# A change to a kernel

A Trainium2 kernel in raw Bass. Each change is traced through the code before it is run; then its result is given, and at the end why.

## The inputs

From the reference program:

~~~python
D_MODEL = 1024
BATCH = 1
SEQ = 256
DEPTH = 1
PLE_DIM = 256
EPS = 1e-6
GLA_HEADS = 4
GLA_DK = D_MODEL // 2 // GLA_HEADS
GLA_DV = D_MODEL // GLA_HEADS
GLA_RANK = 16
GLA_TAU = 16.0
GLA_CHUNK = 64
GLA_QK_W = GLA_HEADS * GLA_DK
GLA_V_W = GLA_HEADS * GLA_DV
ATT_GROUPS = ((128, 1), (512, 4), (2048, 16))
ATT_HEADS_PER_GROUP = 4
ATT_HEAD_DIM = 128
N_ATT_GROUPS = len(ATT_GROUPS)
N_ATT_HEADS = N_ATT_GROUPS * ATT_HEADS_PER_GROUP
ATT_W = ATT_HEADS_PER_GROUP * ATT_HEAD_DIM
ATT_BLOCK = 128
REL_BUCKETS = 32
REL_MAX_DIST = 2048
D_FF = 4 * D_MODEL
NEG_INF = -1e30
SPLIT_SIZES = (GLA_QK_W, GLA_QK_W, GLA_V_W, GLA_V_W, GLA_RANK,
               N_ATT_GROUPS * 3 * ATT_W, 2 * D_MODEL)
IN_COLS = sum(SPLIT_SIZES)
DEPTH_2 = 2
CHUNK = 64
N_MIXERS = 2
N_CONV_LAYERS = (DEPTH_2 + 1) // 2
N_MLA_LAYERS = DEPTH_2 // 2
D_FF_2 = 2816
FFN_RES_WEIGHT = 0.5
CONV_WIDTH = 31
N_HEADS = 8
QK_NOPE = 128
QK_ROPE = 64
V_HEAD = 128
Q_LORA = 512
KV_LORA = 256
Q_BLOCK = 128
def setup_inputs(seed=0):
    out = dict(first_inputs(seed))
    for name, value in second_inputs(seed + 1).items():
        if name != "x":
            out[name + "_2"] = value
    return out
def setup_inputs(seed=0):
    import zlib
    import numpy as np
    out = dict(_drawn_inputs(seed))
    spreads = {}
    factors = {'ln1': 3.483,
     'b_a': 3.555,
     'gla_gn': 7.559,
     'ln2': 3.054,
     'ln3': 54.508,
     'ffn_norm1_2': 5.117,
     'mix_norm_2': 4.343,
     'ffn_norm2_2': 5.973,
     'conv_norm_2': 4.15,
     'mla_q_norm_2': 8.0,
     'mla_kv_norm_2': 8.0,
     'final_norm_2': 8.084}
    for name, (base, spread) in spreads.items():
        noise = np.random.default_rng([zlib.crc32(name.encode()), seed]).standard_normal(out[name].shape)
        drawn = base * np.exp(spread * noise) if base else spread * noise
        out[name] = __import__('jax').numpy.asarray(drawn.astype(out[name].dtype))
    for name, factor in factors.items():
        out[name] = (out[name] * factor).astype(out[name].dtype)
    return out
~~~

## The kernel

This version passes the check below. Parts that the changes do not touch are left out, as marked.

~~~python
from contextlib import ExitStack
import numpy as np
import concourse.bass as bass
from concourse import mybir
F32 = mybir.dt.float32
F32R = mybir.dt.float32r
BF16 = mybir.dt.bfloat16
I32 = mybir.dt.int32
ACT = mybir.ActivationFunctionType
ALU = mybir.AluOpType
AX_X = mybir.AxisListType.X
P = 128
D = 1024
T = 256
NT = T // P
NC = D // P
# ... lines 17 to 20 left out
REST_AHEAD = 4
PLE = 256
GLA_H, GLA_DK, GLA_DV, GLA_RANK, GLA_CHUNK = 4, 128, 256, 16, 64
GLA_QK, GLA_V = GLA_H * GLA_DK, GLA_H * GLA_DV
ATT_GROUPS = ((128, 1), (512, 4), (2048, 16))
ATT_G, ATT_H, HD = 3, 4, 128
# ... lines 27 to 31 left out
MLA_H, NOPE, ROPE, VH, Q_LORA, KV_LORA = 8, 128, 64, 128, 512, 256
MLA_CHUNK = 64
ROPE_THETA = 10000.0
BIAS_N = 384
SHIFTED = T + CONV_W - 1
COL_HA = 2 * GLA_QK + 2 * GLA_V
# ... lines 38 to 46 left out
GAIN_N = _n
COPIES = [(h, q) for h in range(4) for q in range(4)]
# ... lines 49 to 60 stand in the diff
    out = np.zeros((REL_BUCKETS + 1, ATT_G, BIAS_N), np.float32)
    exact = REL_BUCKETS // 2
# ... lines 63 to 74 left out
    half = ROPE // 2
# ... lines 76 to 87 left out
    def __init__(self, name, src, groups, kns, moving, evac, layout="F", width=W, loop=None):
        self.name, self.src, self.groups, self.kns = name, src, groups, kns
        self.moving, self.evac, self.layout, self.width, self.loop = moving, evac, layout, width, loop
# ... lines 91 to 103 left out
def program(nc, a, out):
    with ExitStack() as ctx:
        def sb(name, shape, dt=F32):
            return ctx.enter_context(nc.sbuf_tensor(name, shape, dt))
        def sem(name):
            return ctx.enter_context(nc.semaphore(name))
# ... lines 110 to 112 left out
        parts = sb("parts", [P, 32, 2, T], F32R)
# ... lines 114 to 117 left out
        xa = sb("xa", [P, NC, 2, T], F32R)
# ... lines 119 to 123 left out
        work = sb("work", [P, 5, T])
        t2, gated = work[:, 0:2, :], work[:, 2:4, :]
        sq = sb("sq", [P, 2, 2, T])
        gained = sb("gained", [P, 2, T])
        acc = sb("acc", [P, 2, T])
        root = sb("root", [P, T])
        rstd = sb("rstd", [P, T])
        rstd2 = sb("rstd2", [P, T])
        root_tok = sb("root_tok", [P, NT])
        half_tok = sb("half_tok", [P, NT])
        sum_tok = sb("sum_tok", [P, NT, 4])
        rstd_tok = sb("rstd_tok", [P, NT])
# ... lines 136 to 142 stand in the diff
        ropec = sb("ropec", [P, 1 + P])
        cos = sb("cos", [P, T])
        sin = sb("sin", [P, T])
        consts = sb("consts", [P, 3])
        gain_both = sb("gain_both", [P, NC])
        gain_sq = sb("gain_sq", [P, NC])
        blast = sb("blast", [P, 16])
        mask = sb("mask", [1, 2, P], BF16)
# ... lines 151 to 158 stand in the diff
        dw_rows = sbias[:, 0, 0, :]
        relrow = t1[0:REL_BUCKETS + 1, 0, 0:ATT_G * ATT_H]
# ... lines 161 to 163 left out
        ps = ctx.enter_context(nc.psum_tensor("ps", [P, 2, 2, 512], F32))
        misc = ctx.enter_context(nc.psum_tensor("misc", [P, 4, 512], F32))
# ... lines 166 to 170 left out
        def flat(u, n=1):
            return plain[:, u:u + n, :].rearrange("p a b -> p (a b)")
# ... lines 173 to 175 left out
        def rows(ap):
            return ap.rearrange("(k p) n -> p k n", p=P)
# ... lines 178 to 183 left out
        def wide(ap, at, n):
            v = rows(ap)
            return lambda g, k, m: [(0, n, v[:, k:k + m, at:at + n])]
# ... lines 187 to 190 left out
        w_in = a["w_in"][0]
        K8 = [4, 4]
        K22 = [3, 3, 3, 3, 3, 3, 2, 2]
        K32 = [4] * 8
        def from_xa(k):
            return xa[:, k, :, :]
        def from_parts(c):
            return lambda k: parts[:, c + k, :, :]
# ... lines 199 to 205 stand in the diff
        for g in (2, 0, 1):
            at, (uq, uk, uv) = COL_ATT + g * 3 * ATT_W, ATT_AT[g]
# ... lines 208 to 213 left out
        for kind, g in (("gla", 0), ("gla", 1), ("att", 0), ("gla", 2), ("att", 1), ("gla", 3), ("att", 2), ("att", 3)):
# ... lines 215 to 223 left out
        for kind, g in (("pg", 0), ("pg", 1), ("pp", 0), ("pp", 1), ("pg", 2), ("pp", 2), ("pg", 3), ("pp", 3)):
# ... lines 225 to 237 left out
        pw1 = a["conv_w_pw1_2"][0]
# ... lines 239 to 255 left out
        by = {p.name: p for p in phases}
        blocks, nblk, ngrp, ngate, nkept, nlow = [], 0, 0, 0, 0, 0
        GATES = {"func": 1, "swiglu": 0.5, "glu": 0.5}
# ... lines 259 to 265 stand in the diff
            blocks += [(p, g, j) for g in range(p.groups) for j in range(len(p.kns))]
        moving, made = {}, 0
# ... lines 268 to 275 left out
        for p in phases:
            p.ready = moving[source.get(p.name, p.name if p.name in moving else "w_in")]
# ... lines 278 to 284 stand in the diff
            sums += n
            new_x_at[name] = told
# ... lines 287 to 296 stand in the diff
        def conv_out(i, c):
            return conv_last if (i, c) == (3, 1) else misc[:, i, c * T:(c + 1) * T]
# ... lines 299 to 306 left out
        def conv_taps(c):
            tq = taps[:, c // 4 * P:(c // 4 + 1) * P].rearrange("p (m g) -> p m g", m=8)
            return tq[:, :, 4 * (c % 4):4 * (c % 4) + 4].unsqueeze(3).to_broadcast([P, 8, 4, 32])
# ... lines 310 to 315 stand in the diff
        def softmax_places(ng, par):
            n, par = ng * P, par % 3
# ... lines 318 to 329 left out
        s_setup = sem("s_setup")
        s_x = sem("s_x")
# ... lines 332 to 354 left out
        ready = sem("ready")
        gate_in = sem("gate_in")
        gate_out = sem("gate_out")
        new_x = sem("new_x")
        squared = sem("squared")
        summed = sem("summed")
        norm_sum = sem("norm_sum")
        norm_root = sem("norm_root")
        norm_read = sem("norm_read")
        kept = sem("kept")
# ... lines 365 to 370 stand in the diff
        actq = sem("actq")
        pool = sem("pool")
        s_pe = sem("s_pe")
        s_dv = sem("s_dv")
        s_ac = sem("s_ac")
        order = {"pe": {}, "dv": {}, "ac": {}}
        def name_steps(engine, names):
            for n in names:
                order[engine][n] = len(order[engine]) + 1
# ... lines 380 to 396 stand in the diff
        def pe_did(e, n):
            e.wait_ge(s_pe, order["pe"][n])
        def dv_did(e, n):
            e.wait_ge(s_dv, order["dv"][n])
        def ac_did(e, n):
            e.wait_ge(s_ac, order["ac"][n])
        def locate(s):
            return blocks[s]
# ... lines 405 to 446 left out
        def _(pe):
            mm = nc.tensor.matmul
            def product_group(p, g, i, per, first, part=None):
                bank = (p.group0 + g) % 2
# ... lines 451 to 458 stand in the diff
                    slot = s % RING
# ... lines 460 to 466 left out
                    def high(kk, c, end):
                        mov, w, wh, _, mh, _ = operands(kk, c)
# ... lines 469 to 500 left out
                    else:
                        pe.wait_ge(lo_done, lin(s + 1, RING if i is not None else 0, i))
                        for kk, c in places:
# ... lines 504 to 510 left out
                            _, _, wh, wl, mh, ml = operands(kk, c)
                            terms = [(wh, mh), (wh, ml), (wl, mh)] if F else [(mh, wh), (ml, wh), (mh, wl)]
                            for n, (still, moves) in enumerate(terms):
                                last = mm(ps[:, bank, c, 0:T], still, moves, start=st and n == 0, stop=en and n == 2,
                                          skip_group_check=True)
# ... lines 516 to 525 stand in the diff
                    pe.wait_ge(val_done, by["pw1"].group0 + 7)
                    pe.wait_ge(summed, q + 3)
                for c in range(1 if early else 2):
                    if not early and c == 0:
                        pe.wait_ge(half_squared, 1)
                    if not early and c == 1:
                        pe.wait_ge(squared, q + 4)
                    last = mm(conv_ss, ones[:, :], acc[:, 0, :] if early else sq[:, (q + 3) % 2, c, :],
                              start=early, stop=not early and c == 1, skip_group_check=True)
                if not early:
                    last.then_inc(norm_sum, 1)
            def norm_sum_step(name):
                q, n = pairs[name]
                pe.wait_ge(summed, q + n)
                if norms[name] >= 1:
                    pe.wait_ge(norm_root, norms[name])
                mm(misc[:, 3, 0:T], ones[:, :], acc[:, 0, :], start=True, stop=True,
                   skip_group_check=True).then_inc(norm_sum, 1)
# ... lines 544 to 552 stand in the diff
                    for t in range(NT):
                        k = 2 * q + c
                        last = transpose_to(misc[:, q, c * T + t * P:c * T + (t + 1) * P],
# ... lines 556 to 577 stand in the diff
                              start=True, stop=True)
# ... lines 579 to 588 stand in the diff
                    dv_did(pe, "log")
# ... lines 590 to 594 left out
                    last.then_inc(s_pe, 1)
# ... lines 596 to 649 left out
            def attend(name, step, ng, qk, value, masked=False, par=0):
                l0, l1, p0, p1, _ = softmax_places(ng, par)
                if step == "qk":
# ... lines 653 to 662 left out
                    for t in range(0 if masked else NT):
                        for g in range(ng):
                            o = o1[:, g * T:(g + 1) * T] if t else o0[:, g * P:(g + 1) * P]
                            q, k = qk(g)[0]
                            last = mm(o, q[:, t * P:(t + 1) * P], k[:, 0:(t + 1) * P], start=True, stop=True,
                                      skip_group_check=True)
                        if t == 0:
                            last.then_inc(s_pe, 1)
                    last.then_inc(s_pe, 1)
                if step == "pT":
# ... lines 673 to 676 left out
                            last = transpose_to(o[:, n * P:(n + 1) * P], l[:, n * P:(n + 1) * P])
                    last.then_inc(s_pe, 1)
                if step == "pv":
                    ac_did(pe, f"{name}.pT")
                    o = misc[:, 3, 0:T] if ng > 1 else ps[:, 0, par % 2, 0:T]
                    for g in range(ng):
                        mm(o[:, 0:P], value(g, 0), p0[:, g * P:(g + 1) * P], start=(g == 0), stop=False,
                           skip_group_check=True)
                    for g in range(ng):
                        for t in range(NT):
# ... lines 687 to 689 left out
                    last.then_inc(s_pe, 1)
            def att_head(h, step):
                if step == "qk":
                    if h == 0:
                        pe.wait_ge(kept, by["att_v1"].kept0 + 2)
# ... lines 695 to 746 left out
            for p in phases:
                for groups, turns in p.segments():
# ... lines 749 to 753 left out
                    for g in groups:
# ... lines 755 to 759 left out
                        if p.name == "uq_rope" and g == 0:
# ... lines 761 to 767 stand in the diff
                        if p.name == "ffn1_up0" and g == 18:
# ... lines 769 to 777 stand in the diff
                        if (p.name == "gates" and g % 2 == 0 and g) or p.name == "y_gla0":
# ... lines 779 to 781 left out
                        if p.name == "mlp2" and g == 0:
# ... lines 783 to 787 left out
                            last.then_inc(s_pe, 1)
                        if p.name == "w_pg3":
# ... lines 790 to 792 left out
                            last.then_inc(s_pe, 1)
                        if p.name == "pw1" and g in (3, 5, 7):
                            conv_pair(g // 2 - 1)
                if p.name == "pw1":
                    conv_pair(3)
                    conv_sum(True)
                    conv_sum(False)
                    for _ in range(8):
                        mm(ps[:, 1, 1, 0:T], ones[:, :], cos[:, :], start=True, stop=True, skip_group_check=True)
                if p.name == "mla_kr":
                    norm_sum_step("ckv")
                if p.name == "ukv_v":
                    for i in range(2, MLA_H + 3):
# ... lines 806 to 814 left out
        def _(act):
            act_fn = nc.scalar.activation
            mine = [0]
            def step(ins):
                mine[0] += 1
                ins.then_inc(actq, 1)
                act.wait_ge(actq, mine[0])
# ... lines 822 to 824 left out
            def settle():
                sides[0] += 1
                act.wait_ge(s_ac, sides[0])
            def round_block(p, g, j, s0, i):
                slot, kn = s0 % RING, p.kns[j]
                act.wait_ge(raw_landed[slot], lin(landed[s0], 16, i))
                nc.scalar.copy(wsplit[:, slot, 0:kn, 0, 0:p.width], raw[:, slot, 0:kn, 1, 0:p.width]
                               ).then_inc(hi_done, 1)
# ... lines 833 to 848 left out
            def take_lohalf(p, g, i, per):
                G = p.group0 + g
# ... lines 851 to 854 left out
            def square_pair(name, c, src):
                q = pairs[name][0] + c
                if name == "conv":
                    pe_did(act, f"conv{c}")
                else:
                    act.wait_ge(new_x, new_x_at[name] + (0 if name in SILENT else c + 1))
                if q >= 2:
                    act.wait_ge(summed, q - 1)
                if name == "ln_f":
                    for k in range(2):
                        last = act_fn(sq[:, q % 2, k, :], src[:, k, :], ACT.Square,
                                      scale=gain_sq[:, 2 * c + k:2 * c + k + 1])
                    last.then_inc(squared, 1)
                else:
                    act_fn(sq[:, q % 2, :, :], src, ACT.Square).then_inc(squared, 1)
# ... lines 870 to 934 left out
            def attend(name, ng, what, par=0):
                l0, l1, p0, p1, st = softmax_places(ng, par)
                if what == "exp":
# ... lines 938 to 940 left out
                    act_fn(l1, o1, ACT.Exp, bias=st[:, 3:4], accum_out=st[:, 5:6]).then_inc(s_ac, 1)
                    settle()
                if what == "pT":
# ... lines 944 to 946 left out
                    nc.scalar.copy(p1, o1).then_inc(s_ac, 1)
                    settle()
# ... lines 949 to 964 stand in the diff
                    v = v if len(v.shape) == 1 else v.rearrange("a n -> (a n)")
# ... lines 966 to 973 stand in the diff
                act.dma_start(posi, a["positions_2"][0].partition_broadcast(P)).then_inc(s_setup, 16)
            def angles():
                dv_did(act, "trig")
                act_fn(sin[:, :], gained[:, 0, :], ACT.Sin, scale=0.5)
                act_fn(cos[:, :], gained[:, 1, :], ACT.Sin, scale=-0.5, bias=consts[:, 1:2]).then_inc(s_ac, 1)
                settle()
            for p in phases:
                for groups, turns in p.segments():
# ... lines 982 to 988 left out
                    for g in groups:
                        for j in range(len(p.kns)):
                            ahead(p, g, j, None)
                            if j == 0 and ((p.name == "gates" and g % 2 == 0 and g) or p.name == "y_gla0"):
# ... lines 993 to 1000 stand in the diff
                            nc.scalar.copy(x_tok[:, t, :], misc_flat[:, t * D:(t + 1) * D]).then_inc(s_ac, 1)
                        if p.name == "w_pg0":
                            dv_did(act, "lnf_gain")
                            act_fn(gain_sq[:, :], gain_sq[:, :], ACT.Sqrt, bias=consts[:, 0:1]).then_inc(s_ac, 1)
# ... lines 1005 to 1062 left out
        def _(v):
            vec = nc.vector
            TT, TS, STT = vec.tensor_tensor, vec.tensor_scalar, vec.scalar_tensor_tensor
# ... lines 1066 to 1068 left out
            def step(ins):
                mine[0] += 1
                ins.then_inc(dve, 1)
                v.wait_ge(dve, lin(mine[0], loop[1], loop[0]))
            def done(name, ins):
                ins.then_inc(s_dv, 1)
                v.wait_ge(s_dv, order["dv"][name])
            def keep(p, g, ins):
                ins.then_inc(kept, 1)
                v.wait_ge(kept, p.kept0 + g + 1)
            def rest_block(p, g, j, s0, i):
                slot, kn = s0 % RING, p.kns[j]
                v.wait_ge(hi_done, lin(s0 + 1, RING, i))
                TT(wsplit[:, slot, 0:kn, 1, 0:p.width], raw[:, slot, 0:kn, 1, 0:p.width],
                   wsplit[:, slot, 0:kn, 0, 0:p.width].bitcast(F32), ALU.subtract).then_inc(lo_done, 1)
# ... lines 1084 to 1091 left out
            def split_gained(dst, src, at, n, gain=gain):
                for c in range(n):
                    ins = TS(dst[:, c, 0, :], src[:, c, :], gain[:, at + c:at + c + 1], None, ALU.mult)
                step(ins)
                for c in range(n):
                    STT(dst[:, c, 1, :], src[:, c, :], gain[:, at + c:at + c + 1], dst[:, c, 0, :].bitcast(F32),
                        ALU.mult, ALU.subtract).then_inc(ready, 1)
                halves[0] += n
# ... lines 1100 to 1102 left out
            def split(dst, src, n):
                step(vec.tensor_copy(dst[:, :, 0, :], src))
                TT(dst[:, :, 1, :], src, dst[:, :, 0, :].bitcast(F32), ALU.subtract).then_inc(ready, n)
                halves[0] += n
# ... lines 1107 to 1110 left out
            def evacuate(p, g, i, per):
# ... lines 1112 to 1114 left out
                def taken():
                    if not p.halves(g):
                        v.sem_inc(val_done, 1)
                if p.halves(g):
                    v.wait_ge(lohalf_done, lin(p.low0 + g + 1, per, i))
                    after_split()
                    TT(val[:, :, :], total, lohalf[:, G % 2, :, :], ALU.add).then_inc(val_done, 1)
                    v.wait_ge(val_done, lin(G + 1, per, i))
                    total = val[:, :, :]
# ... lines 1124 to 1132 stand in the diff
                    keep(p, g, STT(units(p.evac[1] + 2 * g, nch), total, scale, bcast(r[:, :], nch),
                                   ALU.mult, ALU.mult))
                    taken()
                if kind == "keep_sq":
                    name, c = ("cq" if g < 2 else "ckv"), g % 2
                    TT(units(2 * g, 2), total, r2, ALU.mult).then_inc(new_x, 1)
                    v.wait_ge(new_x, new_x_at[name] + c + 1)
# ... lines 1140 to 1256 left out
            def conv_weights(c):
                if c == 0:
                    v.wait_ge(const_ready, 1)
                    v.wait_ge(used, by["ffn1_down0"].block0)
                TT(conv_w(c), quad[:, :].unsqueeze(1).unsqueeze(1).to_broadcast([P, 8, 4, 32]), conv_taps(c),
                   ALU.mult).then_inc(conv_w_dve, 1)
            def add_squares(name, c):
# ... lines 1264 to 1271 stand in the diff
                elif c == 2 and n == 2:
                    step(TT(acc[:, :, :], sq[:, q % 2, :, :], sq[:, (q + 1) % 2, :, :], ALU.add))
                    TT(acc[:, 0, :], acc[:, 0, :], acc[:, 1, :], ALU.add).then_inc(summed, 2)
                elif c == 2:
                    TT(acc[:, :, :], sq[:, q % 2, :, :], sq[:, (q + 1) % 2, :, :], ALU.add).then_inc(summed, 2)
                elif c > 2:
                    v.wait_ge(squared, q + c)
                    v.wait_ge(summed, q + c - 1)
# ... lines 1280 to 1323 left out
                    done("st0", vec.tensor_copy(flat(52, 4), misc_flat[:, 0:1024]))
# ... lines 1325 to 1354 left out
            def attend(name, ng, what, dst=None, par=0):
# ... lines 1356 to 1379 left out
                if what == "o":
                    pe_did(v, f"{name}.pv")
                    done(f"{name}.o", vec.tensor_copy(dst, misc[:, 3, 0:T]))
            def head_out(h):
                pe_did(v, f"mla{h}.pv")
                split(parts[:, h:h + 1, :, :], ps[:, 0, h % 2:h % 2 + 1, 0:T], 1)
            def rope_keys():
                pe_did(v, "rope_k")
                step(TT(t1[:, 0, :], misc[:, 2, 0:T], sin[:, :], ALU.mult))
                step(TT(plain[:, 6, :], plain[:, 6, :], cos[:, :], ALU.mult))
                done("rope_k", TT(plain[:, 6, :], plain[:, 6, :], t1[:, 0, :], ALU.add))
            def rope_queries(n):
# ... lines 1392 to 1394 left out
                        ALU.mult))
                step(TT(q, q, bcast(cos[:, :], 2), ALU.mult))
# ... lines 1397 to 1411 stand in the diff
                    ins = vec.tensor_copy(relout[:, g * BIAS_N:(g + 1) * BIAS_N], misc[0:ATT_H, g, 0:BIAS_N])
# ... lines 1413 to 1419 stand in the diff
                step(TS(turn, turn, MAGIC, None, ALU.subtract))
                step(STT(ang, turn, -PI_A, ang, ALU.mult, ALU.add))
# ... lines 1422 to 1430 left out
                done("setup", vec.tensor_copy(sin[:, :], turn))
            for p in phases:
                if p.name == "pw1":
                    v.wait_ge(used, p.block0)
                for groups, turns in p.segments():
# ... lines 1436 to 1451 left out
                    for g in groups:
# ... lines 1453 to 1455 left out
                        for j in range(len(p.kns)):
# ... lines 1457 to 1461 left out
                            if p.name == "ffn1_down0" and (g, j) in TABLES_AT:
# ... lines 1463 to 1468 stand in the diff
                            done("lnf_gain", TT(gain_sq[:, :], gain[:, lnf:lnf + NC], gain[:, lnf:lnf + NC], ALU.mult))
                        if p.name == "ffn1_up0" and g >= 18:
# ... lines 1471 to 1477 left out
                            done("taps", vec.tensor_copy(taps[:, :], misc[:, 1, 0:2 * P]))
# ... lines 1479 to 1494 left out
                        if p.name == "uq_rope" and g == 1:
                            norm_step("ckv", rstd2)
                            rope_keys()
# ... lines 1498 to 1505 stand in the diff
                            step(vec.reciprocal(rstd_tok[:, :], misc[:, 3, T:T + NT]))
# ... lines 1507 to 1556 left out
        def _(pl):
            gp = nc.gpsimd
            mine = [0]
            def step(ins):
                mine[0] += 1
                ins.then_inc(pool, 1)
                pl.wait_ge(pool, mine[0])
            step(gp.memset(ident[:, :], 0.0))
# ... lines 1565 to 1573 stand in the diff
                first = slice(0, MLA_CHUNK) if n == 0 else slice(MLA_CHUNK, P)
                step(gp.memset(mask[:, n, :], 0.0))
                step(gp.memset(mask[:, n, first], value))
# ... lines 1577 to 1582 stand in the diff
            step(gp.memset(tri[0:GLA_CHUNK, GLA_CHUNK:P], 0.0))
            step(gp.memset(quad[:, :], 0.0))
            for q in range(4):
                step(gp.affine_select(out=quad[:, :], in_=quad[:, :], compare_op=ALU.not_equal, fill=1.0,
                                      base=-32 * q, pattern=[[-1, 32]], channel_multiplier=1))
            gp.memset(ones[:, :], 1.0).then_inc(const_ready, 1)
# ... lines 1589 to 1599 left out
            for name, (q0, n) in pairs.items():
# ... lines 1601 to 1622 left out
                if name == "conv":
                    dv_did(pl, "taps")
                    pl.wait_ge(used, by["pw1"].block0)
# ... lines 1626 to 1629 left out
                    pl.wait_ge(pads_zero, 1)
                    shift_copies(0)
                    for c in range(5, NC):
# ... lines 1633 to 1642 stand in the diff
                    pl.wait_ge(squared, q + 1)
                    if name == "conv" and c == 3:
                        pl.wait_ge(norm_sum, norms[name] + 1)
                        pl.sem_inc(summed, 1)
                    elif c == 0:
                        gp.tensor_tensor(acc[:, 0, :], sq[:, q % 2, 0, :], sq[:, q % 2, 1, :], ALU.add
                                         ).then_inc(summed, 1)
                    else:
                        pl.wait_ge(summed, q)
# ... lines 1652 to 1684 left out
~~~

## The check

Each version is built for the chip and then run in the instruction-level simulator with its race detector on. The run must end, and the outputs must be finite and agree with the reference within bounds. A version can fail by a data race, a semaphore race, a deadlock, NaN or inf, wrong values, a read of memory that it has not written, or a refusal by the build. The simulator fills memory that was never written with NaN and refuses most reads of bytes that still belong to an earlier tile. The race detector takes semaphore waits and drains, with what follows from them, as order. Queue order serves between TensorE's matmuls and transposes, except in the row-tile case below; on another engine it does not order a compute instruction's write after an earlier compute instruction's read, whatever the distance. It also counts as data races, when nothing orders them, two engines on one PSUM bank and 32-partition quadrant, reads included; two matmuls from different row tiles of one tiling mode into one bank and quadrant; and two Pool instructions in which different Q7 cores both read or both write the same 16 partitions, the cores being counted from each operand's start partition. A wait on an engine's compute instruction covers its earlier compute instructions. Most reads of SBUF or PSUM bytes last written under another tensor's name are refused, padding included.

## Change 1, to the kernel above

~~~diff
--- before.py
+++ after.py
@@ -49,12 +49,12 @@
 COPIES_ACT, COPIES_DVE, COPIES_POOL = COPIES[0:5], COPIES[5:12], COPIES[12:16]
 SILENT = ("conv", "ffn1_up0", )
 ATT_AT = {2: (64, 68, 72), 0: (32, 36, 44), 1: (40, 48, 56)}
-GLA_AT = {("gla_k", 0): "z", ("gla_k", 1): "log", ("gla_v", 0): "cum", ("gla_v", 1): "q'", ("gla_v", 2): "kdec",
-          ("gla_v", 3): "scores", ("att_q2", 0): "upd0", ("att_q2", 1): "upd2", ("att_k2", 0): "o",
-          ("att_k2", 1): "on0", ("att_v2", 0): "on1", ("att_v2", 1): "oT", ("att_q0", 0): "og0", ("att_q0", 1): "og1"}
+GLA_AT = {("gla_k", 1): "z", ("gla_v", 0): "log", ("gla_v", 1): "cum", ("gla_v", 2): "q'", ("gla_v", 3): "kdec",
+          ("att_q2", 0): "scores", ("att_q2", 1): "upd0", ("att_k2", 0): "upd2", ("att_k2", 1): "o",
+          ("att_v2", 0): "on0", ("att_v2", 1): "on1", ("hr", 0): "oT", ("att_q0", 0): "og0", ("att_q0", 1): "og1"}
 WIDE = (["gla_q", "gla_k", "gla_v", "hr", "w_out", "mlp1", "mlp2", "pw2", "w_o"] + [f"att_{w}{g}" for w in "qkv" for g in range(3)]
         + [f"ffn{n}_{w}{i}" for n in (1, 2) for w in ("up", "down") for i in range(2)])
-TOKENS = {("gla_q", 1): "w_in", ("uq_nope", 1): "ckv", ("ffn2_up1", 1): "ffn2_up1"}
+TOKENS = {("uq_nope", 1): "ckv", ("ffn2_up1", 1): "ffn2_up1"}
 TABLES_AT = [(0, 2), (0, 4), (0, 6), (1, 3), (1, 5)]
 PLE_REST = [("w_pp1", 0, 0), ("w_pg2", 0, 0), ("w_pg3", 0, 0), ("ffn1_up0", 0, 0)]
 def bias_table():
@@ -136,7 +136,6 @@
         ident = sb("ident", [P, P])
         ones = sb("ones", [P, P])
         tri = sb("tri", [P, P])
-        flip = sb("flip", [P, P])
         gain = sb("gain", [P, GAIN_N])
         taps = sb("taps", [P, 2 * P])
         quad = sb("quad", [P, 32])
@@ -151,8 +150,9 @@
         sbias = sb("sbias", [P, 2, ATT_G, T])
         logit = sb("logit", [P, 9 * P])
         probT = work[:, :, :].rearrange("p a b -> p (a b)")[:, 0:9 * P]
-        wa2 = sbias[0:GLA_RANK + 1, 1, 0:2, :].rearrange("p a b -> p (a b)")
-        ha = sbias[0:32, 1, 2, :]
+        wa2 = sbias[:, 1, 0:2, :].rearrange("p a b -> p (a b)")
+        ha = sbias[:, 1, 2, :]
+        w_ha = taps[:, :].rearrange("p (k n) -> p k n", k=NC)
         stat = sb("stat", [P, 24])
         idle = sb("idle", [1, 1])
         gain_rows = logit[0:GAIN_N, 0:P]
@@ -199,7 +199,6 @@
         phases = []
         def add(*args, **kw):
             phases.append(Phase(*args, **kw))
-        add("ha", wide(w_in, COL_HA, P), 1, K8, from_xa, ("ha",), width=P)
         add("gla_q", cols(w_in, 0), 2, K8, from_xa, ("keep", 0))
         add("gla_k", cols(w_in, GLA_QK), 2, K8, from_xa, ("keep", 4))
         add("gla_v", cols(w_in, 2 * GLA_QK), 4, K8, from_xa, ("keep_tok", 8), layout="T")
@@ -259,7 +258,7 @@
         for p in phases:
             p.block0, p.group0, p.gate0, p.kept0, p.low0 = nblk, ngrp, ngate, nkept, nlow
             nlow += sum(p.halves(g) for g in range(p.groups))
-            nkept += p.groups if p.evac[0] in ("ha", "keep", "keep_tok") else 0
+            nkept += p.groups if p.evac[0] in ("keep", "keep_tok") else 0
             nblk += p.groups * len(p.kns)
             ngrp += p.groups
             ngate += int(p.groups * GATES.get(p.evac[0], 0))
@@ -278,7 +277,7 @@
         after = {"w_out": "mlp1", "mlp2": "w_pg", "pw2": "ffn2_up0", "ffn1_down0": "pw1", "ffn2_down0": "ffn1_up1",
                  "ffn1_down1": "mla_a", "w_o": "ffn2_up1"}
         norms, pairs, new_x_at, sums, told = {}, {}, {}, 0, 0
-        for name, n in (("w_in", 4), ("mlp1", 4), ("w_pg", 4), ("ln_f", 4), ("ffn1_up0", 4), ("pw1", 4), ("conv", 4),
+        for name, n in (("mlp1", 4), ("w_pg", 4), ("ln_f", 4), ("ffn1_up0", 4), ("pw1", 4), ("conv", 4),
                         ("ffn2_up0", 4), ("ffn1_up1", 4), ("mla_a", 4), ("cq", 2), ("ckv", 1), ("ffn2_up1", 4)):
             norms[name] = len(norms)
             pairs[name] = (sums, n)
@@ -287,10 +286,9 @@
             told += 0 if name in SILENT else n
         pair_of = {"w_out": "mlp1", "mlp2": "w_pg", **{f"w_pp{g}": "ln_f" for g in range(4)}, "ffn1_down0": "pw1", "pw2": "ffn2_up0",
                    "ffn2_down0": "ffn1_up1", "ffn1_down1": "mla_a", "w_o": "ffn2_up1"}
-        norm_at = {"gla_q": "w_in", "mlp1": "mlp1", "w_pg0": "w_pg", "ffn1_up0": "ln_f", "pw1": "pw1",
+        norm_at = {"mlp1": "mlp1", "w_pg0": "w_pg", "ffn1_up0": "ln_f", "pw1": "pw1",
                    "ffn2_up0": "ffn2_up0", "ffn1_up1": "ffn1_up1", "mla_a": "mla_a", "ffn2_up1": "ffn2_up1",
-                   "ha": "w_in"}
-        del norm_at["gla_q"]
+                   }
         glu = units(8, 4).rearrange("p (s c) t -> p s c t", s=2)
         gains_turned = misc[:, 3, T + P:T + P + GAIN_N]
         conv_last = ps[:, 1 - by["pw1"].group0 % 2, 0, 0:T]
@@ -310,6 +308,8 @@
         x_tok = flat(44, 8).rearrange("p (t n) -> p t n", t=NT)
         out_tok = flat(52, 8).rearrange("p (t n) -> p t n", t=NT)
         gain_row = flat(60, 4)
+        xrow = flat(0, 8).rearrange("p (t n) -> p t n", t=NT)
+        diag = sq[:, 0, :, 0:P]
         def bias_of(h, t):
             b = sbias[:, h % 2, :, :]
             return bass.AP(b.tensor, b.offset + (t + 1) * P - 1, [list(b.ap[0]), [T, ATT_G], [-1, (t + 1) * P]])
@@ -365,6 +365,9 @@
         const_ready = sem("const_ready")
         ple_high = sem("ple_high")
         ident_ready = sem("ident_ready")
+        x_high = sem("x_high")
+        x_copied = sem("x_copied")
+        s_ha = sem("s_ha")
         s_ln1 = sem("s_ln1")
         s_x2 = sem("s_x2")
         dve = sem("dve")
@@ -380,17 +383,17 @@
         def heads(*stages):
             return [f"mla{i - late}.{name}" for i in range(MLA_H + 4) for name, late in stages if 0 <= i - late < MLA_H]
         name_steps("pe", ["ln1T"] + [f"xT{c}" for c in range(4)]
-                   + ["w_in.tokT", "gainT", "rel", "z", "cum", "scores", "koutT", "upd0", "upd1", "upd2", "o", "oT", "att0.qk0", "att0.qk"]
+                   + ["rstd", "gainT", "ha", "rel", "z", "cum", "scores", "koutT", "upd0", "upd1", "upd2", "o", "oT", "att0.qk0", "att0.qk"]
                    + [n for h in range(3) for n in (f"att{h}.pT", f"att{h}.pv", f"att{h + 1}.qk0", f"att{h + 1}.qk")]
                    + ["att3.pT", "att3.pv", "pT", "tapsT", "conv0", "conv1", "conv2", "conv3a", "conv3", "rope_k", "rope_q0", "rope_q1", "ckv.tokT"]
                    + heads(("qk", 0), ("pT", 2), ("pv", 3)) + ["ffn2_up1.tokT", "xtok0", "xtok1"])
-        name_steps("dv", ["ln1", "gain", "rel", "z", "abs", "log", "b", "blast", "gla_in", "attn"]
-                   + ["st0", "st1", "st2", "trig", "on0", "on1", "setup", "og"]
+        name_steps("dv", ["ln1", "ss", "diag", "ha_w", "gain", "ha", "rel", "z", "abs", "log", "b", "blast", "gla_in", "attn"]
+                   + ["st0", "st1", "st2", "trig", "on0", "setup", "on1", "og"]
                    + [f"att{h}.{s}" for h in range(ATT_H) for s in ("max", "norm", "o")]
                    + ["ple_in", "lnf_gain", "taps", "lnf0", "lnf1", "lnf2", "lnf3", "glu0", "glu1", "glu2", "glu3"] + ["convn0a"] + [f"convn{i}" for i in range(4)]
                    + ["rope_k", "rope_q0", "rope_q1"]
                    + heads(("max", 0), ("norm", 1)) + ["outsum", "out"])
-        name_steps("ac", ["log", "expb", "expd", "ktok", "o", "oroot", "trig"]
+        name_steps("ac", ["root", "log", "expb", "expd", "ktok", "o", "oroot", "trig"]
                    + [f"att{h}.{s}" for h in range(ATT_H) for s in ("exp", "pT")]
                    + ["lnf_gain"] + ["conv0a", "conv0", "conv1", "conv2", "conv3"] + heads(("exp", 0), ("pT", 2))
                    + ["xtok0", "xtok1", "outroot"])
@@ -451,8 +454,6 @@
                 if p.group0 + g >= 2 and (part is None or 0 in part):
                     pe.wait_ge(val_done, lin(p.group0 + g - 1, per, i))
                 nk = sum(p.kns)
-                if p.name == "ha":
-                    input_sum(0)
                 for j in range(len(p.kns)) if part is None else part:
                     kn = p.kns[j]
                     s = p.block(g, j)
@@ -516,10 +517,8 @@
                     last.then_inc(used, 1)
                     if j == 0 and ((p.name == "gates" and g % 2 == 0 and g) or p.name == "y_gla0"):
                         att_head(g // 2 - 1 if g else 3, "pT")
-                    if p.name == "ha":
-                        input_sum(j + 1)
-                if p.name == "ha":
-                    input_sum(3)
+                    if p.name == "gla_q" and g == 1 and j == 0:
+                        first_rstd()
             def conv_sum(early):
                 q = pairs["conv"][0]
                 if early:
@@ -544,9 +543,12 @@
             def transpose_to(dst, src, n=P):
                 return nc.tensor.transpose(dst, src, ident[0:n, 0:n])
             pe.wait_ge(ident_ready, 1)
+            for _ in range(5):
+                transpose_to(ps[:, 1, 1, 0:P], ident[:, :])
             pe.wait_ge(s_ln1, 16)
             transpose_to(ps[:, 0, 0, 0:NC], gain_rows[0:NC, :], NC).then_inc(s_pe, 1)
-            xrow = flat(0, 8).rearrange("p (t n) -> p t n", t=NT)
+            for _ in range(8):
+                transpose_to(ps[:, 1, 1, 0:P], ident[:, :])
             for q in range(4):
                 pe.wait_ge(s_x if q < 2 else s_x2, 16)
                 for c in range(2):
@@ -556,22 +558,28 @@
                                             xrow[:, t, k * P:(k + 1) * P])
                 last.then_inc(s_pe, 1)
             pe.wait_ge(const_ready, 1)
-            def input_sum(q):
-                pe.wait_ge(squared, q + 1)
-                for c in range(2):
-                    last = mm(misc[:, 3, 0:T], ones[:, :], sq[:, q % 2, c, :], start=(q == 0 and c == 0),
-                              stop=(q == 3 and c == 1), skip_group_check=True)
-                last.then_inc(summed, 1)
-                if q == 3:
-                    pe.wait_ge(summed, 4)
-                    pe.sem_inc(norm_sum, 1)
+            def first_rstd():
+                dv_did(pe, "diag")
+                pe.wait_ge(x_copied, 1)
+                for t in range(NT):
+                    last = mm(misc[:, 0, t * P:(t + 1) * P], ones[:, :], diag[:, t, :], start=True, stop=True,
+                              skip_group_check=True)
+                last.then_inc(s_pe, 1)
+            def low_rank():
+                dv_did(pe, "ha_w")
+                pe.wait_ge(x_copied, 4)
+                for k in range(NC):
+                    q = 32 * (k % 3)
+                    last = mm(misc[q:q + 32, 3, 0:T], w_ha[:, k, :], x[:, k, :], start=k < 3, stop=k >= NC - 3,
+                              skip_group_check=True)
+                last.then_inc(s_pe, 1)
             def token_roots(name):
                 pe.wait_ge(norm_root, norms[name] + 1)
                 for t in range(NT):
                     last = transpose_to(misc[:, 3, T + t:T + t + 1], root[0:1, t * P:(t + 1) * P], 1)
                 last.then_inc(s_pe, 1)
             def relative_bias():
-                pe.wait_ge(s_setup, 16 * 6)
+                pe.wait_ge(s_setup, 16 * 8)
                 for g in range(ATT_G):
                     last = mm(misc[0:ATT_H, g, 0:BIAS_N],
                               relrow[:, g * ATT_H:(g + 1) * ATT_H], onehot[:, g * BIAS_N:(g + 1) * BIAS_N],
@@ -579,10 +587,9 @@
                 last.then_inc(s_pe, 1)
             def gla_step(k):
                 if k == "z":
-                    pe.wait_ge(kept, 1)
                     dv_did(pe, "rel")
                     for t in range(NT):
-                        last = mm(misc[:, t, :], ha[0:GLA_RANK + 1, t * P:(t + 1) * P], wa2,
+                        last = mm(misc[:, t, :], ha[:, t * P:(t + 1) * P], wa2,
                                   start=True, stop=True)
                     last.then_inc(s_pe, 1)
                 if k == "cum":
@@ -761,7 +768,7 @@
                             key_turn()
                         if p.name == "uq_nope" and g == 0:
                             query_turns()
-                        if g == 0 and p.name in norm_at and p.name != "ha":
+                        if g == 0 and p.name in norm_at:
                             norm_sum_step(norm_at[p.name])
                         if p.name == "ffn2_up1" and g in (18, 19):
                             tokens_of_x(g - 18)
@@ -769,9 +776,10 @@
                             norm_sum_step("ffn1_up0")
                         if (p.name, g) in TOKENS:
                             token_roots(TOKENS[p.name, g])
-                        if p.name == "gla_q" and g == 1:
+                        if p.name == "gla_k" and g == 0:
                             pe.wait_ge(s_rows, 16 * (len(GAINS) - 1))
                             transpose_to(gains_turned, gain_rows, GAIN_N).then_inc(s_pe, 1)
+                            low_rank()
                             relative_bias()
                         if (p.name, g) in GLA_AT:
                             gla_step(GLA_AT[p.name, g])
@@ -949,16 +957,32 @@
             act.dma_start(gain_rows[0:NC, :], a["ln1"].rearrange("a (c p) -> (a c) p", p=P)).then_inc(s_ln1, 16)
             act.wait_ge(ident_ready, 1)
             load_table(ACT.Sqrt)
+            dv_did(act, "ln1")
             for c in range(4):
+                if c >= 2:
+                    round_block(*locate(c - 2), c - 2, None)
                 pe_did(act, f"xT{c}")
+                for k in (2 * c, 2 * c + 1):
+                    last = act_fn(xa[:, k, 0, :], misc[:, c, (k % 2) * T:(k % 2 + 1) * T], ACT.Copy,
+                                  scale=gain[:, k:k + 1])
+                last.then_inc(x_high, 1)
+            round_block(*locate(2), 2, None)
+            def copy_input(c):
+                act.wait_ge(ready, 2 * c + 2)
                 nc.scalar.copy(x[:, 2 * c:2 * c + 2, :], misc[:, c, :].rearrange("p (k t) -> p k t", k=2)
-                               ).then_inc(new_x, 1)
-            for c in range(4):
-                round_block(*locate(c), c, None)
-                square_pair("w_in", c, x[:, 2 * c:2 * c + 2, :])
+                               ).then_inc(x_copied, 1)
+            copy_input(0)
+            act.wait_ge(const_ready, 1)
+            round_block(*locate(3), 3, None)
+            copy_input(1)
+            dv_did(act, "ss")
+            act_fn(root_tok[:, :], half_tok[:, :], ACT.Sqrt, bias=consts[:, 0:1], scale=1.0 / D).then_inc(s_ac, 1)
+            settle()
             round_block(*locate(4), 4, None)
-            act.wait_ge(const_ready, 1)
+            copy_input(2)
+            copy_input(3)
             def small_inputs():
+                act.dma_start(w_ha[:, :, 0:GLA_RANK], rows(w_in)[:, :, COL_HA:COL_HA + GLA_RANK]).then_inc(s_ha, 16)
                 at = 0
                 for name, n in GAINS:
                     v = a[name]
@@ -966,8 +990,9 @@
                     if at:
                         act.dma_start(gain_rows[at:at + n, :], v.rearrange("(c p) -> c p", p=P)).then_inc(s_rows, 16)
                     at += n
-                act.dma_start(wa2[0:GLA_RANK, :], a["w_a2"][0]).then_inc(s_setup, 16)
-                act.dma_start(wa2[GLA_RANK:GLA_RANK + 1, :], a["b_a"]).then_inc(s_setup, 16)
+                for q in range(3):
+                    act.dma_start(wa2[32 * q:32 * q + GLA_RANK, :], a["w_a2"][0]).then_inc(s_setup, 16)
+                act.dma_start(wa2[96:97, :], a["b_a"]).then_inc(s_setup, 16)
                 act.dma_start(relrow[0:REL_BUCKETS, :], a["rel_bias"]).then_inc(s_setup, 16)
                 act.dma_start(onehot, a["bias_c"].rearrange("b g j -> b (g j)")).then_inc(s_setup, 16)
                 act.dma_start(ropec[:, :], a["rope_c"]).then_inc(s_setup, 16)
@@ -993,8 +1018,8 @@
                                 attend(f"att{g // 2 - 1 if g else 3}", ATT_G, "pT")
                         if g == 0 and p.name in norm_at:
                             norm_step(norm_at[p.name])
-                            if p.name == "ha":
-                                small_inputs()
+                        if p.name == "gla_q" and g == 0:
+                            small_inputs()
                         if p.name == "ffn2_up1" and g in (19, 20):
                             t = g - 19
                             pe_did(act, f"xtok{t}")
@@ -1124,9 +1149,6 @@
                 else:
                     v.wait_ge(used, lin(p.block(g, len(p.kns) - 1) + 1, RING if i is not None else 0, i))
                     after_split()
-                if kind == "ha":
-                    keep(p, g, TT(ha[0:GLA_RANK, :], total[0:GLA_RANK, 0, :], rstd[0:GLA_RANK, :], ALU.mult))
-                    taken()
                 if kind == "keep":
                     r = rstd2 if p.name in ("ukv_nope",) else rstd
                     scale = p.evac[2] if len(p.evac) > 2 else 1.0
@@ -1264,8 +1286,9 @@
                 q, n = pairs[name]
                 if c == n:
                     v.wait_ge(squared, q + n)
+                if (c == 2 or c == n == 1) and norms[name]:
+                    v.wait_ge(norm_sum, norms[name])
                 if c == 2 or c == n == 1:
-                    v.wait_ge(norm_sum, norms[name])
                     v.wait_ge(squared, q + min(n, 2))
                 if c == n == 1:
                     TT(acc[:, 0, :], sq[:, q % 2, 0, :], sq[:, q % 2, 1, :], ALU.add).then_inc(summed, 1)
@@ -1397,15 +1420,36 @@
                 done(f"rope_q{n}", TT(q, q, t1[:, :, :], ALU.add))
             pe_did(v, "ln1T")
             done("ln1", vec.tensor_copy(gain[:, 0:NC], ps[:, 0, 0, 0:NC]))
-            for c in range(4):
-                v.wait_ge(new_x, c + 1)
+            def square_sum(half):
+                v.wait_ge(s_x if half == 0 else s_x2, 16)
+                part = xrow[:, :, half * D // 2:(half + 1) * D // 2]
+                for t in range(NT):
+                    ins = STT(work[:, 2 * t:2 * t + 2, :].rearrange("p a b -> p (a b)"), part[:, t, :], 1.0,
+                              part[:, t, :], ALU.mult, ALU.mult, accum_out=sum_tok[:, t, half:half + 1])
+                step(ins)
+            def low_input(c):
+                v.wait_ge(x_high, c + 1)
                 after_split()
-                split_gained(xa[:, 2 * c:2 * c + 2, :, :], x[:, 2 * c:2 * c + 2, :], 2 * c, 2)
-                if c == 1:
-                    for s in range(2):
-                        rest_block(*locate(s), s, None)
-            for s in range(2, REST_AHEAD):
-                rest_block(*locate(s), s, None)
+                for k in (2 * c, 2 * c + 1):
+                    STT(xa[:, k, 1, :], misc[:, c, (k % 2) * T:(k % 2 + 1) * T], gain[:, k:k + 1],
+                        xa[:, k, 0, :].bitcast(F32), ALU.mult, ALU.subtract).then_inc(ready, 1)
+                halves[0] += 2
+            square_sum(0)
+            low_input(0)
+            low_input(1)
+            rest_block(*locate(0), 0, None)
+            low_input(2)
+            rest_block(*locate(1), 1, None)
+            low_input(3)
+            square_sum(1)
+            done("ss", TT(half_tok[:, :], sum_tok[:, :, 0], sum_tok[:, :, 1], ALU.add))
+            rest_block(*locate(2), 2, None)
+            ac_did(v, "root")
+            step(vec.reciprocal(rstd_tok[:, :], root_tok[:, :]))
+            for t in range(NT):
+                ins = TS(diag[:, t, :], ident[:, :], rstd_tok[:, t:t + 1], None, ALU.mult)
+            done("diag", ins)
+            rest_block(*locate(3), 3, None)
             def relative_bias():
                 pe_did(v, "rel")
                 for g in range(ATT_G):
@@ -1413,7 +1457,7 @@
                 done("rel", ins)
             def angles():
                 ang, turn = val[:, 0, :], val[:, 1, :]
-                v.wait_ge(s_setup, 16 * 6)
+                v.wait_ge(s_setup, 16 * 8)
                 step(vec.tensor_copy(ang, posi))
                 step(TS(ang, ang, ropec[:, 0:1], None, ALU.mult))
                 step(TS(turn, ang, 1.0 / TWO_PI, MAGIC, ALU.mult, ALU.add))
@@ -1463,6 +1507,9 @@
                                 conv_weights(TABLES_AT.index((g, j)))
                         if g == 0 and p.name in norm_at:
                             norm_step(norm_at[p.name])
+                        if p.name == "gla_q" and g == 0:
+                            pe_did(v, "rstd")
+                            step(vec.tensor_copy(rstd[:, :], misc[:, 0, 0:T]))
                         if p.name == "w_pg0":
                             lnf, f1 = GAIN_AT["ln_f"], GAIN_AT["ffn_norm1_2"]
                             TT(gain_both[:, :], gain[:, lnf:lnf + NC], gain[:, f1:f1 + NC], ALU.mult)
@@ -1498,8 +1545,12 @@
                         if p.name == "uq_nope" and g in (1, 2):
                             rope_queries(g - 1)
                         if p.name == "gla_q" and g == 1:
-                            pe_did(v, "gainT")
+                            v.wait_ge(s_ha, 16)
+                            done("ha_w", TT(w_ha, w_ha, gain[:, 0:NC].unsqueeze(2).to_broadcast([P, NC, 32]), ALU.mult))
+                        if p.name == "gla_k" and g == 0:
+                            pe_did(v, "ha")
                             done("gain", vec.tensor_copy(gain[:, NC:GAIN_N], gains_turned[:, NC:GAIN_N]))
+                            done("ha", TT(ha[0:96, :], misc[0:96, 3, 0:T], rstd[0:96, :], ALU.mult))
                             relative_bias()
                         if (p.name, g) in TOKENS:
                             pe_did(v, f"{TOKENS[p.name, g]}.tokT")
@@ -1565,9 +1616,6 @@
             step(gp.affine_select(out=ident[:, :], in_=ident[:, :], compare_op=ALU.not_equal, fill=1.0, base=0,
                                   pattern=[[-1, P]], channel_multiplier=1))
             pl.sem_inc(ident_ready, 1)
-            step(gp.memset(flip[:, :], 0.0))
-            step(gp.affine_select(out=flip[:, :], in_=flip[:, :], compare_op=ALU.not_equal, fill=1.0,
-                                  base=1 - P, pattern=[[1, P]], channel_multiplier=1))
             step(gp.memset(relrow[REL_BUCKETS:REL_BUCKETS + 1, :], 1.0))
             step(gp.memset(consts[:, 0:1], EPS))
             for n, value in ((0, 1.0), (1, NEG)):
@@ -1577,6 +1625,8 @@
             step(gp.memset(consts[:, 1:2], TWO_PI / 4))
             step(gp.memset(consts[:, 2:3], EPS * EPS))
             step(gp.memset(ha, 1.0))
+            step(gp.memset(wa2, 0.0))
+            step(gp.memset(w_ha, 0.0))
             step(gp.memset(tri[:, :], 1.0 / 16.0))
             step(gp.affine_select(out=tri[:, :], in_=tri[:, :], compare_op=ALU.is_ge, fill=0.0, base=0,
                                   pattern=[[1, P]], channel_multiplier=-1))
@@ -1633,10 +1683,9 @@
                         conv_weights(c)
                     pl.wait_ge(conv_w_ready, NC - 5)
                     shift_copies(1)
-                if name == "w_in":
-                    continue
-                pl.wait_ge(norm_sum, norms[name])
-                if name not in ("w_in", "conv"):
+                if norms[name]:
+                    pl.wait_ge(norm_sum, norms[name])
+                if name != "conv":
                     continue
                 for c in range(n):
                     q = q0 + c
~~~

### Trace

1. Hunks in order.
- `GLA_AT` moves each GLA step from `z` to `oT` one group later; `TOKENS` loses `("gla_q", 1)`.
- `flip` goes. `wa2` and `ha` become 128-partition views of `sbias`; `w_ha` is a view of `taps`, [128, 8, 32].
- Phase `ha` goes, with its evacuation and its norm entry `w_in`. `xrow`, and `diag` in `sq`, are named.
- New semaphores are `x_high`, `x_copied` and `s_ha`. The step lists change.
- PE gets warm-up transposes, `first_rstd` and `low_rank`, and the `s_setup` target becomes 128.
- ACT rounds the input from `misc` and copies `x` later. DVE adds `square_sum`, `low_input`, `diag`, the `rstd` copy, `ha_w` and `ha`. Pool zeroes `wa2` and `w_ha`. Waits for norm 0 are guarded.

2. Input banks: can ACT and DVE read one `misc` bank together? For c=0, ACT waits `xT0`, reads bank 0 twice and raises `x_high` to 1. `low_input(0)` waits for 1 and raises `ready` to 2. Only then does `copy_input(0)` read bank 0, at `2*c+2` = 2. For c=3 the values are `x_high` 4, `ready` 8 and the copy at 8. The three reads of each bank are in a chain. The ACT scale reads `gain` after `dv_did(act, "ln1")`.

3. Does this start-up cycle? ACT rounds block 0 before waiting `xT2`, and block 1 before `xT3`. DVE wants `hi_done` 1 after `low_input(1)` and 2 after `low_input(2)`. Block 2 is rounded after the last high half, before `copy_input(0)`. DVE does `ss` before `rest_block(2)`. ACT waits `ss` after block 3, then gives `root`; DVE waits `root` after rest 2. Each wait points backwards.

4. `square_sum(half)`: columns 0:512 follow `s_x` and 512:1024 follow `s_x2`, the same split as the PE transposes. The output is 512 floats in `work[:, 2t:2t+2]`, which matches two units of 256. The sums enter `sum_tok[:, t, half]`. `step` waits on the last instruction, which covers the earlier one, and `ss` adds columns 0 and 1. ACT takes sqrt(sum/D + EPS), with `consts` ordered by its `const_ready` wait.

5. `first_rstd`: `ones` times diag(rstd) gives rstd[n] in every partition. It writes `misc` bank 0, last read by `copy_input(0)` (`x_copied` 1) and by `low_input(0)`, which precedes `diag`. It sits inside `gla_q` g=1, j=0, while DVE waits `rstd` before evacuating g=0. Is that a deadlock? With `group0` now 0, g=1 gives 0+1 < 2, so there is no `val_done` wait. Block 2 was finished before `diag`. The cycle does not exist.

6. `low_rank`: k=0,3,6 go to partitions 0:32, k=1,4,7 to 32:64, k=2,5 to 64:96. `start` is true for k=0,1,2 and the closing ones are k=5,6,7, one per strip. The Trainium skill's PSUM page says `first_mm` clears bits per bank and written quadrant without clearing data, so the strips are independent and the gains at columns T+P onward survive. All contract 128 rows, so no second row tile appears.

7. The product: `ha[0:96]` holds three partial sums times `rstd`, and rows 96:128 stay 1.0 from Pool. `wa2` repeats `w_a2` at rows 0, 32 and 64 and has `b_a` at row 96; the rest is zero. The 128-row matmul returns ha·w_a2 + b_a. Columns 16:32 of `w_ha` are zero, so nothing unwritten is read.

8. Ordering of those bytes: the Pool memsets are stepped before `const_ready`, and ACT waits for it before `small_inputs` issues the DMAs. DVE waits `s_ha` 16, then does `ha_w`. PE waits `ha_w` and `x_copied` 4. DVE waits `ha`, and `z` waits `rel`, which comes later on DVE than `ha`. All close.

9. Can the gain transpose write `misc` bank 3 while `copy_input(3)` reads it? Its printed wait is only `s_rows`, and issuing a DMA on ACT's queue does not show that an ACT copy ended. Block 5 is rounded on ACT after that copy. A PE product of `gla_k` g=0 ahead of the transpose would cover it. The product call is in the left-out lines, but the same placement is implied by `first_rstd`, which runs within a product. No printed line breaks it.

10. Counts. `s_setup`: 3 + 1 + rel, onehot, ropec, posi = 8, and both waits say 128. PE order is rstd, gainT, ha, rel, as emitted. DVE order is ln1, ss, diag, ha_w, gain, ha, rel; ACT starts with root. `mlp1` becomes norm 0 with pairs from 0; `new_x` loses four in both the count and the increments. DVE skips the zero wait, and `summed` goes 2, 3, 4 as before. The place of `setup` between `on0` and `on1` depends on left-out call sites.

11. Removing one group flips every later `bank = (p.group0 + g) % 2`. `conv_last` follows the parity. The eight fillers at `ps[:, 1, 1, 0:T]` are fixed. Could they hit unread data of the last `pw1` group? `conv_sum(False)` waits for `squared` q+4, which needs conv3 and so the last GLU evacuation. Nothing is lost there. MLA's fixed `ps[:, 0, par % 2]` against the first `w_o` group turns on its `ready` wait, which is left out.

12. `sq` reuse: `diag` is read by PE before the `rstd` copy, and `mlp1` squares come after the whole GLA. `taps` is rewritten only at `w_pg3`. `rstd_tok` now comes from `root_tok`, in the same token layout that `keep_tok` uses.

13. Forecast: nothing printed fails. The riskiest new access is the late ACT copy of `misc` before PE overwrites it. It is closed for bank 0 by `pe.wait_ge(x_copied, 1)`, and for the low-rank and bias matmuls by `pe.wait_ge(x_copied, 4)`. What remains is the bank parity at `w_o` and the hidden call sites. A pass is expected.

Verdict before the run: it passes the check (chance of passing: 69 in 100).

### Result

The version failed with a data race.

~~~text
PsumBankConflict: PSUM bank conflict (core 0): DVE READ(ps) and the earlier PE WRITE(ps) both use PSUM bank 1, partitions 0-31, and nothing orders them: the earlier instruction is PE instruction #8011 and engine DVE is only synchronized with PE instructions through #7999.
Prior Instruction I-9174 :  PE Matmult out=[dt.float32@ps_set+512:[[2048, 128], [1, 512]]] in=[dt.float32r@parts_set+1024:[[16384, 128], [1, 512]], dt.float32r@wsplit_set+13440:[[16384, 128], [1, 128]]] start_tensor_calc=False stop_tensor_calc=False tile_size=(128, 128) tile_position=(0, 0) 
Current Instruction I-15039 : DVE TensorCopy wait:S[s_pe]>=61 out=[dt.float32r@parts_set+1536:[[16384, 128], [1, 256]]] in=[dt.float32@ps_set+512:[[2048, 128], [1, 256]]]  update:S[dve]++1
~~~

## Trying a fix

Step 11 left this open: in I-15039, `head_out(3)` reads `ps[:, 0, 1, 0:T]` after `mla3.pv` (61), while I-9174, #8011, likely the early `w_o` product, writes that bank; the DVE knows #7999. Removing `ha` flipped `w_o` to bank 0. The write and read of heads must always take the opposite bank.

~~~diff
--- before.py
+++ after.py
@@ -293,4 +293,5 @@
         gains_turned = misc[:, 3, T + P:T + P + GAIN_N]
         conv_last = ps[:, 1 - by["pw1"].group0 % 2, 0, 0:T]
+        head_bank = 1 - by["w_o"].group0 % 2
         def conv_out(i, c):
             return conv_last if (i, c) == (3, 1) else misc[:, i, c * T:(c + 1) * T]
@@ -686,5 +687,5 @@
                 if step == "pv":
                     ac_did(pe, f"{name}.pT")
-                    o = misc[:, 3, 0:T] if ng > 1 else ps[:, 0, par % 2, 0:T]
+                    o = misc[:, 3, 0:T] if ng > 1 else ps[:, head_bank, par % 2, 0:T]
                     for g in range(ng):
                         mm(o[:, 0:P], value(g, 0), p0[:, g * P:(g + 1) * P], start=(g == 0), stop=False,
@@ -1406,5 +1407,5 @@
             def head_out(h):
                 pe_did(v, f"mla{h}.pv")
-                split(parts[:, h:h + 1, :, :], ps[:, 0, h % 2:h % 2 + 1, 0:T], 1)
+                split(parts[:, h:h + 1, :, :], ps[:, head_bank, h % 2:h % 2 + 1, 0:T], 1)
             def rope_keys():
                 pe_did(v, "rope_k")
~~~

With `w_o` group 0 in `ps` half 0, `head_bank` is 1, so the heads and the early product no longer share a bank, as before the change. The last group before `w_o` again shares the heads' half, as it did. No semaphore count or space changes. The risk is a left-out line that names a fixed `ps` half during the heads, or a later fault that this one hid; the earlier phases ran clean. Chance of passing: 85 in 100.

The patched version passed the check.

The run confirms that the heads' half of `ps` was the fault; the patch, not run on a chip, cures it and adds no wait. The early `w_o` product, and the last group before it, were guesses at left-out lines.

## Why change 1 failed

No two engines may be unordered on one bank and quadrant, by the check and the message. Before the change, parity kept the heads and the first `w_o` group in different halves. The Trainium skill's PSUM page makes the clash a `PSUM_COLLISION` on trn2, with wrong reads. Here the matmul also changes the columns that DVE still has to read, so a chip could return wrong values (not run).

The trace in hindsight. Step 11 went wrong. It found that every later bank flips, then set the real place aside: "MLA's fixed `ps[:, 0, par % 2]` against the first `w_o` group turns on its `ready` wait". It assumed that such a wait could order the bank.

The printed `split` raises `ready` once per head, with the last read of that head. A wait for heads 0 to 2 therefore frees chunk 2 as an operand and says nothing of head 3's read. The wait before I-9174 is left out; that it does not reach head 3's read is inferred from the message. The `val_done` wait counts product groups only, and `head_out` raises no `val_done`. Thus, with these waits, a literal half of `ps` is safe only by parity against `w_o`. `conv_last`, written with `1 - by["pw1"].group0 % 2`, already showed which uses follow the count and which do not.

Step 13 listed "the bank parity at `w_o`" as a remainder and still forecast a pass. It was also wrong to rank the late ACT copy of `misc` as the riskiest access, since that copy drew no message. The start-up steps drew no message, in the failing version or in the patched version, and their counts for `s_setup` and the first step names hold.

To carry over. When a change adds or removes an odd number of groups that alternate PSUM banks, check every literal bank index against the new parity. A wait on an operand's readiness does not by itself order a read of another value in the output bank that comes after the increment that the wait counts.
